# A change to a kernel

A Trainium2 kernel in raw Bass. Each change is traced through the code before it is run; then its result is given, and at the end why.

## The inputs

From the reference program:

~~~python
D_MODEL = 1024
BATCH = 1
SEQ = 512
DEPTH = 2
N_MIXERS = 2
N_A = (DEPTH + 1) // 2
N_B = DEPTH // 2
MLA_HEADS = 16
MLA_Q_RANK = 512
MLA_KV_RANK = 256
MLA_NOPE = 64
MLA_ROPE = 32
MLA_V = 64
MLA_IN = MLA_Q_RANK + MLA_KV_RANK + MLA_ROPE
DSA_HEADS = 16
DSA_KV_HEADS = 4
DSA_GROUP = DSA_HEADS // DSA_KV_HEADS
DSA_HEAD_DIM = 64
IDX_HEADS = 8
IDX_DIM = 64
TOPK_MAX = 256
DSA_IN = (DSA_HEADS * DSA_HEAD_DIM + 2 * DSA_KV_HEADS * DSA_HEAD_DIM
          + IDX_HEADS * IDX_DIM + IDX_DIM + IDX_HEADS)
MEM_LEN = 256
XA_HEADS = 4
XA_HEAD_DIM = D_MODEL // XA_HEADS
FFN_HIDDEN = -(-8 * D_MODEL // (3 * 256)) * 256
REL_BUCKETS = 32
REL_MAX_DIST = 128
Q_BLOCK = 128
ROPE_BASE = 10000.0
LN_EPS = 1e-5
RMS_EPS = 1e-6
ALPHA = (2 * DEPTH) ** 0.25
BETA = (8 * DEPTH) ** -0.25
gather_rows = jax.vmap(lambda table, idx: table[idx])
DEPTH_2 = 1
ATTN_W = D_MODEL // 2
N_ATTN_HEADS = 8
HEAD_DIM = ATTN_W // N_ATTN_HEADS
POOL_W = D_MODEL - ATTN_W
D_FF = 2816
CONV_W = 3
def setup_inputs(seed=0):
    out = dict(first_inputs(seed))
    for name, value in second_inputs(seed + 1).items():
        if name != "x":
            out[name + "_2"] = value
    return out
def setup_inputs(seed=0):
    import zlib
    import numpy as np
    out = dict(_drawn_inputs(seed))
    spreads = {}
    factors = {'mla_q_norm': 8.0,
     'mla_kv_norm': 8.0,
     'norm1_g_2': 8.0,
     'norm2_g_2': 8.0,
     'pool_scale_2': 3.237,
     'ffn_conv_b_2': 8.0,
     'final_g_2': 2.878}
    for name, (base, spread) in spreads.items():
        noise = np.random.default_rng([zlib.crc32(name.encode()), seed]).standard_normal(out[name].shape)
        drawn = base * np.exp(spread * noise) if base else spread * noise
        out[name] = __import__('jax').numpy.asarray(drawn.astype(out[name].dtype))
    for name, factor in factors.items():
        out[name] = (out[name] * factor).astype(out[name].dtype)
    return out
~~~

## The kernel

This version passes the check below. Parts that the changes do not touch are left out, as marked.

~~~python
from contextlib import ExitStack
import numpy as np
import concourse.bass as bass
from concourse import mybir
ALU = mybir.AluOpType
ACT = mybir.ActivationFunctionType
F32 = mybir.dt.float32
F32R = mybir.dt.float32r
BF16 = mybir.dt.bfloat16
I32 = mybir.dt.int32
P = 128
S, D, MEM = 512, 1024, 256
DC = D // P
NQ = S // P
# ... lines 15 to 17 left out
QRANK, KVRANK, NOPE, ROPE, HEADS = 512, 256, 64, 32, 16
# ... lines 19 to 28 left out
UW = 2048
# ... lines 30 to 39 left out
UNIT0, TILE0, UNITS, TILES = {}, {}, {}, {}
# ... lines 41 to 50 left out
STEP0 = {"mla": 4, "xa0": 68, "dsa": 84, "xa1": 148, "fox": 164}
# ... lines 52 to 55 left out
HALF = [slice(0, S // 2), slice(S // 2, S)]
# ... lines 57 to 81 left out
K_ID, K_PERM, K_ONES, K_CM, K_CNT = 0, 128, 256, 384, 896
K_FREQ, K_THR = 960, 961
K_SEL = 968
K_FOLD = 1224
K_N = 1256
# ... lines 87 to 115 left out
def build_program(nc, A, consts, out):
    ctx = ExitStack()
    with ctx:
        def sem(name):
            return ctx.enter_context(nc.semaphore(name))
# ... lines 121 to 125 left out
        def at(name, shape, offset, dt=F32):
            return nc.alloc_sbuf_tensor_at(name, shape, dt, offset=offset)
# ... lines 128 to 137 left out
        KC = keep("KC", [P, K_N])
# ... lines 139 to 151 left out
        region = top[0]
        XH = keep("XH", [P, DC, S], F32R)
        XL = keep("XL", [P, DC, S], F32R)
        arena = top[0]
        assert arena + 104 * 1024 <= end, (arena, end)
        KB = 1024
        IDN = KC[:, K_ID:K_ID + P]
        PERM = KC[:, K_PERM:K_PERM + P]
        ONES = KC[:, K_ONES:K_ONES + P]
        FOLD = KC[:, K_FOLD:K_FOLD + 32]
        SEL = [KC[:, K_SEL + P * h:K_SEL + P * h + P] for h in range(2)]
        def cm(qb):
            return KC[:, K_CM + S - P - P * qb:K_CM + S]
# ... lines 165 to 213 left out
        BI = at("BI", [P, HEADS, 1280], arena + 24 * KB)
        QI = at("QI", [P, 4, S], arena + 24 * KB)
        KI = at("KI", [P, S], arena + 32 * KB)
        RL = at("RL", [P, 2, S], arena + 34 * KB)
        VD = at("VD", [P, NQ, 256], arena + 40 * KB)
        SC = at("SC", [P, 1280], arena + 44 * KB)
        KP = at("KP", [P, 2, S], arena + 49 * KB)
        PB_D = at("PB_D", [P, 4, S], region)
# ... lines 222 to 229 stand in the diff
        DEL = at("DEL", [P, 2, 3, 4 * HEADS], region + 11 * KB, BF16)
        PI = at("PI", [P, S], arena + 56 * KB, I32)
        PK = at("PK", [P, S], arena + 58 * KB)
        PKE = at("PKE", [P, 2, P], arena + 60 * KB)
        RB = at("RB", [P, 3, HEADS], arena + 61 * KB)
        DW = at("DW", [P, 2, 4, HEADS], arena + 62 * KB)
        DB = at("DB", [P, 2, 3, HEADS], arena + 63 * KB, BF16)
        DE = at("DE", [P, 2, 3, 4 * HEADS], arena + 64 * KB, BF16)
# ... lines 238 to 253 left out
        bank = [ctx.enter_context(nc.psum_tensor(f"bank{i}", [P, 512], F32)) for i in range(8)]
# ... lines 255 to 258 left out
        tile_ready = sem("tile_ready")
# ... lines 260 to 297 left out
        max_done = sem("max_done")
        negmax_done = sem("negmax_done")
        exp_done = sem("exp_done")
        rsum_done = sem("rsum_done")
        probs_ready = sem("probs_ready")
        turned = sem("turned")
        pt_done = sem("pt_done")
        av_done = sem("av_done")
        rope_key = sem("rope_key")
        head_staged = [sem(f"head_staged{hh}") for hh in range(4)]
# ... lines 308 to 314 stand in the diff
        even_hi = sem("even_hi")
        even_split = sem("even_split")
        idx_ready = sem("idx_ready")
        idx_relu = sem("idx_relu")
        idx_acc = sem("idx_acc")
        topk = [sem(f"topk{qb}") for qb in range(NQ)]
        masked_step = sem("masked_step")
        rel_in = sem("rel_in")
# ... lines 323 to 328 left out
        rel_step = sem("rel_step")
# ... lines 330 to 333 left out
        offsets_done = sem("offsets_done")
        bias_free = sem("bias_free")
# ... lines 336 to 375 left out
        REL_N = 6 + 3 + 2 * (6 + 1 + 4) + 2
        BIAS_CREDIT = 8
# ... lines 378 to 381 left out
        BOFF = [0, 128, 384, 768]
        AXX = mybir.AxisListType.X
        PBUF = {"mla": PB_M, "xa0": PB_X, "xa1": PB_X, "dsa": PB_D, "fox": PB_F}
        PTB = {"mla": PT_M, "xa0": PT_X, "xa1": PT_X, "dsa": PT_D, "fox": PT_F}
# ... lines 386 to 389 left out
        def head_rows(hh):
            return slice(64 * (hh % 2), 64 * (hh % 2) + 64)
        EVEN0 = {"mla_o": 1, "fox_o": 1 + HEADS // 2}
        W_HALF = [slice(0, UW // 2), slice(UW // 2, UW)]
        SHARED = {"ln1": UNIT0["xa_o0"] + 5, "ln2": UNIT0["ffn_down0"] + 12,
# ... lines 395 to 402 left out
        def wide(w, c0):
            wv = chunks(w)
            def unit(i, raw):
                r = raw.rearrange("p (c n) -> p c n", n=256)
                cols = bass.ds(i * 256 + c0, 256)
                return [(r[:, 0:4], wv[:, 0:4, cols]), (r[:, 4:8], wv[:, 4:8, cols])]
# ... lines 409 to 467 left out
        def _(sp):
            sp.dma_start(IDN, consts[:, K_ID:K_ID + P]).then_inc(id_in, 16)
# ... lines 470 to 472 left out
            def load_constants():
                rest = K_ID + P
                sp.dma_start(KC[:, rest:], consts[:, rest:K_N]).then_inc(small_in, 16)
                sp.dma_start(KROT[:, :, :],
                             consts[:, K_REP:K_ALL].rearrange("p (k n) -> p k n", n=P)).then_inc(small_in, 16)
            def load(name, i, j):
# ... lines 479 to 484 left out
                for dst, part in parts:
                    sp.dma_start(dst, part).then_inc(w_loaded[slot], 16)
            def mla_staging():
# ... lines 488 to 493 left out
                def group(g, first):
                    for hh in range(4):
                        lo = NOPE * (hh % 2)
                        if not first:
                            sp.wait_ge(logits_ready, g * 16 + (STEP0["mla"] - 16 + 4 * hh + 4))
# ... lines 499 to 502 left out
                        if hh % 2:
                            if not first:
                                sp.wait_ge(av_done, g * 16 + (STEP0["mla"] - 16 + 4 * hh + 4))
                            pair = hh // 2
                            sp.dma_start(V_M[:, :, P * pair:P * pair + P],
                                         VM[:, :, bass.ds(g * 256 + P * pair, P)]).then_inc(values_staged[pair], 16)
# ... lines 509 to 544 left out
                def at(d):
                    q, r = divmod(lag + i + d, steps)
                    return it + q, r
# ... lines 548 to 567 left out
        def split_hi(act, u, par, wait):
            act.wait_ge(w_loaded[par], wait[2])
            if wait[0] is not None:
                act.wait_ge(wait[0], wait[1])
            nc.scalar.activation(WH[:, par, :], RAW[:, par, :], ACT.Copy).then_inc(w_hi, 1)
        def split_lo(dve, u, par):
            dve.wait_ge(w_hi, u + 1)
            nc.vector.tensor_tensor(WL[:, par, :], RAW[:, par, :], f32(WH[:, par, :]),
                                    ALU.subtract).then_inc(w_split, 1)
        def next_hi(act, name, i, j, used, count):
# ... lines 578 to 580 left out
            par = (UNIT0[name] + j) % 2
# ... lines 582 to 589 left out
        def _(pe):
# ... lines 591 to 651 left out
            def half_means(name, rows_ready):
                sem_z, last = rows_ready
                idx = int(name[2:])
                for h in range(2):
                    to = bank[4 + 2 * h][:, HALF[h]]
# ... lines 657 to 666 left out
            def half_squares(name, h):
                to = bank[5 + 2 * h][:, HALF[h]]
# ... lines 669 to 672 left out
            def gate_squares(h):
                to = bank[5 + 2 * h][:, HALF[h]]
# ... lines 675 to 677 left out
                nc.tensor.matmul(to, ONES, half_square(DC - 1, h), start=False, stop=True).then_inc(half_var, 1)
            def in_halves(name, xs, fill, amid=None):
                t = TILE0[name]
                slots = [(UNIT0[name] + u) % 2 for u in range(2)]
                for h in range(2):
                    for u in range(2):
# ... lines 684 to 688 left out
                        for c in range(DC):
# ... lines 690 to 694 left out
                            for k in range(2):
                                wh, wl = w[k][c]
                                to = bank[(t + 2 * u + k) % 4][:, HALF[h]]
# ... lines 698 to 734 left out
            def x_squares(h):
                to = bank[5 + 2 * h][:, HALF[h]]
# ... lines 737 to 750 left out
            def attention(name, groups, heads, logits, av, o_free, staged):
# ... lines 752 to 754 left out
                def do_logits(g, i):
                    staged("qk", g, i)
                    pe.wait_ge(max_done, g * steps + (s0 + (i // 2 * 2 - 2 if xa else i - 3)))
# ... lines 758 to 943 left out
            def down_stage(f):
                name = f"ffn_down{f}"
                def unit(i, j, first, last):
# ... lines 947 to 949 left out
                    for n in (6, 7, 0, 1, 2, 3, 4, 5) if first else range(DC):
# ... lines 951 to 953 left out
                        for c in range(2):
                            x = i * 2 + c
                            w = [h[:, slot, D * c + P * n:D * c + P * n + P] for h in (WH, WL)]
                            hh, hl = HH[:, bass.ds(x, 1), :], HL[:, bass.ds(x, 1), :]
# ... lines 958 to 964 left out
                with pe.Fori(0, 4) as pair:
# ... lines 966 to 976 left out
            def row_tiles(tiles0, cols, n):
                for k in range(NQ):
# ... lines 979 to 981 left out
                    three(bank[t % 4][:, 0:n], cols, x, weights_first=False).then_inc(tile_ready, 1)
# ... lines 983 to 990 left out
            nidx = slice(64, 64 + IDXH)
            for k in range(NQ):
                mm = nc.tensor.transpose(bank[(t + 1) % 4][:, IDXH * k:IDXH * k + IDXH], KP[nidx, 0, P * k:P * k + P],
                                         KC[nidx, K_ID + 64:K_ID + 64 + IDXH])
# ... lines 995 to 1008 left out
            for i in range(4):
                wait_unit("dsa_q", i)
                slot = (UNIT0["dsa_q"] + i) % 2
                for k in range(2):
# ... lines 1013 to 1018 left out
                    for n, cols in enumerate(HALF):
                        for c in range(DC):
                            (wh, wl), (xh, xl) = w[c], xpairs()[c]
                            for m, (a, b) in enumerate(((wh, xh), (wh, xl), (wl, xh))):
                                mm = nc.tensor.matmul(bank[t % 4][:, cols], a, b[:, cols], start=(n == 0 and c == 0 and m == 0),
                                                      stop=(n == 1 and c == DC - 1 and m == 2))
                            if n == 1 and c == DC - 1:
                                mm.then_inc(tile_ready, 1)
                            if c % 2:
                                index_score(IDXH * (2 * i + k) + 4 * n + c // 2)
            wait_unit("dsa_k", 0)
            slot = UNIT0["dsa_k"] % 2
            for k in range(2):
                t = TILE0["dsa_k"] + k
# ... lines 1033 to 1038 stand in the diff
                tile_start(t)
                nc.tensor.matmul(bank[t % 4][:, :], SEL[k % 2], KP[:, k // 2, :], start=True, stop=True).then_inc(tile_ready, 1)
            pe.wait_ge(rel_step, REL_N)
            pe.wait_ge(tile_free, TILE0["dsa_o"])
# ... lines 1043 to 1048 stand in the diff
                    if by_act:
                        pe.wait_ge(steps_act, kg2 * 4 + (8 * kb + 2 * par + k // 4 + 1))
                    elif kb < 3:
                        pe.wait_ge(steps_dve, kg2 * 12 + (24 * kb + 6 * par + k - k // 4))
# ... lines 1053 to 1062 stand in the diff
                    for par in range(2):
                        bias_group(kb, kg2, par)
            def dsa_logits(g, i, b):
                hh, qb = divmod(i, 4)
                w = P * qb + P
                return nc.tensor.matmul(b[:, 0:w], QD[:, hh // 2, P * qb:P * qb + P], K_D[:, hh % 2, 0:w],
                                        start=True, stop=True)
            def dsa_staged(what, g, i):
# ... lines 1071 to 1075 left out
            def dsa_values(hh, kb):
                left = 64 * (hh // 4) if hh % 2 == 0 else 64 * ((hh // 4 - 1) % 4)
                return VK[:, kb, left:left + P]
            pe.wait_ge(keys_padded, 2)
            pe.wait_ge(bias_free, BIAS_CREDIT + 40)
            attention("dsa", 1, 16, dsa_logits, head_av("dsa", dsa_values), dsa_o_free, dsa_staged)
# ... lines 1082 to 1107 left out
            def fox_logits(g, i, b):
                hh, qb = divmod(i, 4)
# ... lines 1110 to 1121 left out
            def turn_block(to, b, right):
                for k in range(4):
                    mm = nc.tensor.transpose(to[:, P * k:P * k + P], GX[:, 4 * right + k, P * b:P * b + P], IDN)
# ... lines 1125 to 1143 left out
        def _(act):
# ... lines 1145 to 1215 left out
            def attention(name, groups, heads, scale, out_tile, after=None):
# ... lines 1217 to 1219 left out
                def exps(g, i):
                    w = MEM if xa else P * (i % 4) + P
                    if scale is None:
                        act.wait_ge(max_done, g * steps + (s0 + i + 1))
# ... lines 1224 to 1250 left out
            def head_hi(g, hh):
                r = head_rows(hh)
                copy(XH[r, bass.ds(g * 2 + hh // 2, 1), :], bank[6 + hh % 2][r, :]).then_inc(x_hi if hh % 2 else even_hi, 1)
# ... lines 1254 to 1343 left out
            def mod_load(m):
                if not isinstance(m, int) or m > 0:
                    act.wait_ge(mod_step, m * MOD_S - 3)
                act.dma_start(MB[:, :, :], mod_wv[:, :, bass.ds(m * P, P)]).then_inc(mod_loaded, 16)
            def cross_attention(layer, stage):
# ... lines 1349 to 1376 left out
                def queries(i, j):
                    for k in range(2):
                        act.wait_ge(tile_ready, i * 2 + (TILE0[q] + k + 1))
                        copy(QX[:, bass.ds(i * 2 + k, 1), :], bank[(TILE0[q] + 2 * j + k) % 4][:, :]).then_inc(tile_free, 1)
# ... lines 1381 to 1387 left out
            def hidden(f):
                name = f"ffn_in{f}"
                def unit(i, j):
# ... lines 1391 to 1402 left out
                    else:
                        for n, b in enumerate((b0, b1)):
# ... lines 1405 to 1407 left out
                            nc.scalar.activation((SG, HF)[n][:, j, :], b[:, :], ACT.Identity,
                                                 scale=COL[:, bass.ds(i + w2, 1)],
                                                 bias=COL[:, bass.ds(i + cb, 1)]).then_inc(tap_done, 1)
# ... lines 1411 to 1415 left out
                    copy(HH[:, bass.ds(i, 1), :], HF[:, j, :]).then_inc(hid_hi, 1)
# ... lines 1417 to 1469 left out
            act.wait_ge(tile_free, TILE0["dsa_v"] + 4)
# ... lines 1471 to 1476 left out
            act.sem_inc(bias_free, BIAS_CREDIT)
            act.wait_ge(v_moved, 1)
            act.wait_ge(rel_step, REL_N)
            act.wait_ge(offsets_done, 1)
# ... lines 1481 to 1486 left out
            def bias_out(kb, kg2, par):
                act.wait_ge(step_used, kg2 * 16 + (32 * kb + 8 * par + 8 + 8))
                for qb in range(kb, NQ):
                    src = bank[4 * par + qb][:, :].rearrange("q (k h) -> q h k", h=HEADS)
                    k0 = kg2 * 64 + (32 * par + P * kb + BOFF[qb])
                    copy(BI[:, :, bass.ds(k0, 32)], src).then_inc(bias_free, 1)
# ... lines 1493 to 1506 left out
            for c in range(DC):
                act.wait_ge(o_copied, 2 + HEADS)
                if c == 0:
                    act.wait_ge(av_done, STEP0["dsa"] + 64)
# ... lines 1511 to 1616 left out
        def _(dve):
# ... lines 1618 to 1625 left out
            for c in range(DC):
                dve.wait_ge(x_upper, c + 1)
                nc.vector.tensor_tensor(XL[:, c, :], bank[c][:, :], f32(XH[:, c, :]), ALU.subtract).then_inc(x_split, 1)
# ... lines 1629 to 1645 left out
            for k in range(2):
                nc.vector.tensor_scalar(TRN[:, :], ANG[:, :], float(1 / two_pi), 0.25 * k, ALU.mult, ALU.add).then_inc(turns_dve, 1)
                dve.wait_ge(turns_dve, 6 * k + 1)
                nc.vector.tensor_scalar(TRN[:, :], TRN[:, :], magic, None, ALU.add).then_inc(turns_dve, 1)
                dve.wait_ge(turns_dve, 6 * k + 2)
                nc.vector.tensor_scalar(TRN[:, :], TRN[:, :], -magic, None, ALU.add).then_inc(turns_dve, 1)
                dve.wait_ge(turns_dve, 6 * k + 3)
                nc.vector.scalar_tensor_tensor(out=RT[:, k, :], in0=TRN[:, :], scalar=-c1, in1=ANG[:, :],
                                               op0=ALU.mult, op1=ALU.add).then_inc(turns_dve, 1)
# ... lines 1655 to 1657 left out
                nc.vector.scalar_tensor_tensor(out=RT[:, k, :], in0=TRN[:, :], scalar=-c2, in1=RT[:, k, :],
                                               op0=ALU.mult, op1=ALU.add).then_inc(turns_dve, 1)
                dve.wait_ge(turns_dve, 6 * k + 5)
                nc.vector.scalar_tensor_tensor(out=RT[:, k, :], in0=TRN[:, :], scalar=-c3, in1=RT[:, k, :],
                                               op0=ALU.mult, op1=ALU.add).then_inc(turns_dve, 1)
# ... lines 1663 to 1672 left out
            def rank_lows(cs, count):
                for n, c in enumerate(cs):
                    dve.wait_ge(c_affine, count + 2 * n + 2)
                    nc.vector.tensor_tensor(CL[:, c, :], CR[:, c, :], f32(CH[:, c, :]), ALU.subtract).then_inc(c_split, 1)
            def rope(r):
# ... lines 1678 to 1682 left out
                nc.vector.tensor_tensor(KR[:, :] if r == 0 else x, RP[:, 0, :], RP[:, 1, :], ALU.add).then_inc(rope_dve, 1)
# ... lines 1684 to 1699 left out
            def attention(name, groups, heads, scale, bias, out_tile, before=None):
# ... lines 1701 to 1703 left out
                def maxima(g, i):
# ... lines 1705 to 1711 left out
                    nc.vector.tensor_tensor_reduce(pb, logits_bank(name, i)[:, 0:w], in1, -scale if negated else 1.0,
                                                   -TAKEN if negated else TAKEN, ALU.add, ALU.min if negated else ALU.max,
                                                   MX[:, i % 4:i % 4 + 1]).then_inc(max_done, 1)
                def negate(g, i):
                    if name != "mla":
                        return
                    dve.wait_ge(max_done, g * steps + (s0 + i + 1))
# ... lines 1719 to 1747 left out
            def o_lo(fill, hi0):
                def out_tile(g, k):
                    dve.wait_ge(x_hi, hi0 + k + 1)
                    nc.vector.tensor_tensor(XL[:, k, :], bank[4 + k % 4][:, :], f32(XH[:, k, :]),
                                            ALU.subtract).then_inc(x_split, 1)
                return out_tile
            def head_lo(fill, hi0):
                def out_tile(g, hh):
# ... lines 1756 to 1760 left out
                    nc.vector.tensor_tensor(XL[r, pair, :], bank[6 + hh % 2][r, :], f32(XH[r, pair, :]),
                                            ALU.subtract).then_inc(x_split if hh % 2 else even_split, 1)
# ... lines 1763 to 1766 left out
            def proj_units(stage, gain=None, split_last=True, between=None):
                def unit(i, j):
                    for k in range(2):
# ... lines 1770 to 1785 left out
                        elif gain is None:
                            nc.vector.scalar_tensor_tensor(out=ZB[:, c, :], in0=XT[:, c, :], scalar=ALPHA, in1=b[:, :],
                                                           op0=ALU.mult, op1=ALU.add).then_inc(tile_free, 1)
                        else:
                            nc.vector.scalar_tensor_tensor(out=XT[:, c, :], in0=b[:, :],
                                                           scalar=MODC[:, bass.ds(i * 2 + (gain + k), 1)], in1=XT[:, c, :],
                                                           op0=ALU.mult, op1=ALU.add).then_inc(tile_free, 1)
# ... lines 1793 to 1798 left out
            def norm(name, src, mean_bank, ready, last_lo=None):
                k = NORM_I[name]
                if mean_bank is not None:
                    dve.wait_ge(mean_ready, k + 1)
                    for c in range(DC):
                        dve.wait_ge(*ready(c))
                        nc.vector.tensor_tensor(ZB[:, c, :], ZB[:, c, :], mean_bank[:, :], ALU.subtract).then_inc(centred, 1)
# ... lines 1806 to 1809 left out
            def half_centre(name, ready, h):
                dve.wait_ge(half_mean, CENTRED[name, h] + 1)
                for c in range(DC):
                    dve.wait_ge(*ready(c))
                    z = ZB[:, c, HALF[h]]
                    nc.vector.tensor_tensor(z, z, bank[4 + 2 * h][:, HALF[h]], ALU.subtract).then_inc(half_centred, 1)
            def shared_lo(name):
                u, cols = SHARED[name], W_HALF[0]
                dve.wait_ge(w_hi, u + 1)
                dve.wait_ge(w_part, SHARED_N[name])
                nc.vector.tensor_tensor(WL[:, u % 2, cols], RAW[:, u % 2, cols], f32(WH[:, u % 2, cols]),
                                        ALU.subtract).then_inc(w_split, 1)
# ... lines 1822 to 1824 left out
            def half_low(name, h, src, c):
                dve.wait_ge(half_hi, 8 * SPLIT[name, h] + c + 1)
                nc.vector.tensor_tensor(XL[:, c, HALF[h]], src[:, c, HALF[h]], f32(XH[:, c, HALF[h]]),
                                        ALU.subtract).then_inc(half_split, 1)
# ... lines 1829 to 1846 left out
            def low(fill, src, c):
                dve.wait_ge(x_hi, c + (x_hi0(fill) + 1))
                tile = bass.ds(c, 1)
                nc.vector.tensor_tensor(XL[:, tile, :], src[:, tile, :], f32(XH[:, tile, :]),
                                        ALU.subtract).then_inc(x_split, 1)
# ... lines 1852 to 1857 left out
            def mod_products(m, n):
# ... lines 1859 to 1871 left out
                nc.vector.tensor_tensor(ACC[:, 0, :], ACC[:, 0, :], ACC[:, 1, :], ALU.add).then_inc(mod_step, 1)
# ... lines 1873 to 1875 left out
                nc.vector.tensor_reduce(MODP[:, bass.ds(n, 1), :], ACCT[:, :].rearrange("p (b r) -> p b r", r=32),
                                        AXX, ALU.add).then_inc(mod_step, 1)
            def cross_attention(layer, stage):
                def memory_lows(i):
                    for n in range(4) if i == 2 else ():
                        dve.wait_ge(m_hi, 4 * layer + n + 1)
                        nc.vector.tensor_tensor(ML[:, 2 * n:2 * n + 2, :],
                                                bank[4 + n][:, :].rearrange("p (c m) -> p c m", m=MEM),
                                                f32(MH[:, 2 * n:2 * n + 2, :]), ALU.subtract).then_inc(m_split, 1)
# ... lines 1885 to 1899 left out
            def mod_columns(f):
# ... lines 1901 to 1903 left out
                nc.vector.tensor_tensor(MODC[:, m], bank[5][:, S // 2:S // 2 + MOD_N], COL[:, b + MOD_N * f:b + MOD_N * f + MOD_N],
                                        ALU.add).then_inc(mod_out, 1)
            def hidden(f):
                name = f"ffn_in{f}"
                def unit(i, j):
# ... lines 1909 to 1917 left out
                    else:
                        for n, b in enumerate((b0, b1)):
                            y = (SG, HF)[n]
                            dve.wait_ge(tap_done, i * 2 + (n + 1))
                            for m, tap in enumerate(("conv_w1", "conv_w0")):
# ... lines 1923 to 1925 left out
                                nc.vector.scalar_tensor_tensor(
                                    out=y[:, j, s:S], in0=b[:, 0:S - s], scalar=COL[:, bass.ds(i + (COLS[tap] + FC * n), 1)],
                                    in1=y[:, j, s:S], op0=ALU.mult, op1=ALU.add).then_inc(conv_acc, 1)
# ... lines 1929 to 1934 left out
                    nc.vector.tensor_tensor(HL[:, bass.ds(i, 1), :], HF[:, j, :], f32(HH[:, bass.ds(i, 1), :]),
                                            ALU.subtract).then_inc(hid_split, 1)
# ... lines 1937 to 1945 left out
                with dve.Fori(0, 4) as pair:
# ... lines 1947 to 1949 left out
                for c in range(DC):
                    dve.wait_ge(y_ready, DC * f + c + 1)
                    if f < 2 and c == DC - 1:
                        for h, cols in enumerate(HALF):
                            nc.vector.scalar_tensor_tensor(out=ZB[:, c, cols], in0=XT[:, c, cols], scalar=ALPHA,
                                                           in1=bank[c][:, cols], op0=ALU.mult,
                                                           op1=ALU.add).then_inc(y_free if h else half_in, 1)
                    elif f < 2:
                        nc.vector.scalar_tensor_tensor(out=ZB[:, c, :], in0=XT[:, c, :], scalar=ALPHA, in1=bank[c][:, :],
                                                       op0=ALU.mult, op1=ALU.add).then_inc(y_free, 1)
                        if c < 4:
                            cols = slice(UW // 4 * c, UW // 4 * c + UW // 4)
                            dve.wait_ge(w_hi, opening + 1)
                            ins = nc.vector.tensor_tensor(WL[:, opening % 2, cols], RAW[:, opening % 2, cols],
                                                          f32(WH[:, opening % 2, cols]), ALU.subtract)
                            if c == 3:
                                ins.then_inc(w_split, 1)
                    else:
                        nc.vector.scalar_tensor_tensor(out=XT[:, c, :], in0=bank[c][:, :], scalar=MODC[:, 40 + c:41 + c],
                                                       in1=XT[:, c, :], op0=ALU.mult, op1=ALU.add).then_inc(y_free, 1)
# ... lines 1970 to 1981 left out
            def rows_of(buf, qb):
                return buf[:, BOFF[qb]:BOFF[qb] + P * qb + P]
# ... lines 1984 to 1995 left out
            for i in range(NQ * IDXH):
                qb, h = NQ - 1 - i // IDXH, i % IDXH
                w = P * qb + P
                sc = SC[:, BOFF[qb]:BOFF[qb] + w]
                dve.wait_ge(idx_relu, i + 1)
                if h == 0:
                    nc.vector.scalar_tensor_tensor(out=sc, in0=RL[:, i % 2, 0:w], scalar=WIX[:, qb, h:h + 1], in1=cm(qb),
                                                   op0=ALU.mult, op1=ALU.add).then_inc(idx_acc, 1)
                else:
                    dve.wait_ge(idx_acc, i)
                    nc.vector.scalar_tensor_tensor(out=sc, in0=RL[:, i % 2, 0:w], scalar=WIX[:, qb, h:h + 1], in1=sc,
                                                   op0=ALU.mult, op1=ALU.add).then_inc(idx_acc, 1)
                if qb < NQ - 1:
                    if h == 0:
                        dve.wait_ge(idx_acc, i)
                    top(3 if qb == 2 or h % 2 == 0 else 2)
            dve.wait_ge(idx_acc, NQ * IDXH)
            while min(n_top[1:]) < TOPK // 4:
# ... lines 2014 to 2028 stand in the diff
            def steps(kb, step, k):
                dve.wait_ge(step_used, step + 1)
                nc.vector.tensor_scalar(ST[:, k % 8, P * kb:S], PQ[:, P * kb:S], PKS[:, 0, bass.ds(step, 1)], None,
                                        ALU.is_ge).then_inc(steps_dve, 1)
            for kb in range(3):
                with dve.Fori(0, 2) as kg2:
                    for k in range(16):
                        if k % 4:
                            steps(kb, kg2 * 16 + (32 * kb + k), k)
            with dve.Fori(0, 2) as kg2:
# ... lines 2039 to 2046 stand in the diff
                    nc.vector.tensor_copy(K_D[rows, h, :], KD[rows, g, :]).then_inc(keys_copied, 1)
            def dsa_before(g, i):
                if i % 16 == 12 and i < 48:
                    dve.wait_ge(logits_ready, STEP0["dsa"] + i + 4)
                    dsa_keys(i // 16 + 1)
            dve.wait_ge(tile_free, TILE0["dsa_o"])
# ... lines 2053 to 2058 stand in the diff
            next_lo(dve, "dsa_v", 0, 0)
            cross_attention(1, "dsa_o")
            hidden(1)
            def mod_gains():
                mod_columns(1)
                dve.wait_ge(mod_out, 2)
                for gain, sc, g in ((G1, 8, "norm1"), (G2, 32, "norm2")):
                    nc.vector.scalar_tensor_tensor(out=gain[:, :], in0=MODC[:, sc:sc + 8], scalar=1.0,
                                                   in1=COL[:, COLS[g]:COLS[g] + 8], op0=ALU.add,
# ... lines 2068 to 2089 left out
            nc.vector.scalar_tensor_tensor(out=FG[:, 2, :], in0=FG[:, 0, :], scalar=0.0, in1=FG[:, 1, :],
                                           op0=ALU.min, op1=ALU.subtract).then_inc(f_dve, 1)
# ... lines 2092 to 2094 left out
            nc.vector.tensor_tensor_scan(FG[:, 3, :], FG[:, 1, :], FG[:, 2, :], 0.0, ALU.mult, ALU.add).then_inc(f_dve, 2)
# ... lines 2096 to 2100 left out
            for g, w in enumerate(WINDOWS):
# ... lines 2102 to 2106 left out
                for d in range(g + 1):
# ... lines 2108 to 2110 left out
                    pool(nc.vector.tensor_tensor(dst[:, s:S], src[:, s:S], src[:, 0:S - s], ALU.add))
                    src = dst
                pool(nc.vector.tensor_tensor(PW[:, 0, 0:16], src[:, 0:16], KC[:, K_CNT + 16 * g:K_CNT + 16 * g + 16], ALU.mult))
                nc.vector.tensor_tensor(PW[:, 0, 0:16], PW[:, 0, 0:16], u[:, 0:16], ALU.subtract)
                pool(nc.vector.scalar_tensor_tensor(out=PW[:, 0, 16:S], in0=src[:, 16:S], scalar=1.0 / w, in1=u[:, 16:S],
                                                    op0=ALU.mult, op1=ALU.subtract))
                dve.wait_ge(pool_hi, g + 1)
                nc.vector.tensor_tensor(PLL[:, g, :], PW[:, 0, :], f32(PLH[:, g, :]), ALU.subtract).then_inc(pool_split, 1)
                next_lo(dve, "fox_qk", g, g)
            heads = slice(0, FOXH)
            dve.wait_ge(f_dve, 4)
            nc.vector.tensor_scalar(FG[heads, 0, :], FG[heads, 3, :], 8.0, None, ALU.mult).then_inc(f_dve, 1)
            for k in range(3):
# ... lines 2124 to 2126 left out
                if k < 2:
                    nc.vector.tensor_tensor(FG[heads, k + 1, :], FG[heads, k, :], F3[heads, 0, k, :],
                                            ALU.subtract).then_inc(f_dve, 1)
# ... lines 2130 to 2132 left out
            for g in range(4):
                dve.wait_ge(x_hi, x_hi0("fox_o") + g + 1)
                nc.vector.tensor_tensor(XL[:, 4 + g, :], UF[:, g, :], f32(XH[:, 4 + g, :]), ALU.subtract).then_inc(x_split, 1)
            next_lo(dve, "fox_pool", 0, 0)
            attention("fox", 1, 8, 0.125, lambda g, i: cm(i % 4), head_lo("fox_o", x_hi0("fox_o") + 4))
            proj_units("fox_o", gain=16, split_last=False)
            u = UNIT0["fox_o"] + 5
            for h, cols in enumerate(W_HALF):
# ... lines 2141 to 2144 left out
                ins = nc.vector.tensor_tensor(WL[:, u % 2, cols], RAW[:, u % 2, cols], f32(WH[:, u % 2, cols]), ALU.subtract)
# ... lines 2146 to 2155 left out
        def _(pool):
            nc.gpsimd.memset(RAW[:, 1, DC * P:], 0.0).then_inc(slot_cleared, 1)
            pool.dma_start(POSI[:, :], A["positions"].broadcast_to((P, S))).then_inc(pos_in, 16)
# ... lines 2159 to 2178 left out
            for c in range(DC):
                pool.wait_ge(x_split, FILL0["x0"] + c + 1)
                nc.gpsimd.tensor_tensor(XT[:, c, :], f32(XH[:, c, :]), f32(XL[:, c, :]), ALU.add).then_inc(x_kept, 1)
            def mean_sum(idx, tile):
                for c in range(1, MEAN_TILES[idx]):
# ... lines 2184 to 2186 left out
                    nc.gpsimd.tensor_tensor(ZS[:, :], ZB[:, 0, :] if c == 1 else ZS[:, :], ZB[:, c, :],
                                            ALU.add).then_inc(z_summed, 1)
# ... lines 2189 to 2192 left out
            def shared_lo(name):
                u, cols = SHARED[name], W_HALF[1]
                pool.wait_ge(w_hi, u + 1)
                nc.gpsimd.tensor_tensor(WL[:, u % 2, cols], RAW[:, u % 2, cols], f32(WH[:, u % 2, cols]),
                                        ALU.subtract).then_inc(w_part, 1)
# ... lines 2198 to 2201 left out
            def cross_attention(layer):
# ... lines 2203 to 2207 left out
                for c in range(1, DC):
# ... lines 2209 to 2211 left out
                    nc.gpsimd.tensor_tensor(ZS[:, :], SQ[:, 0, :] if c == 1 else ZS[:, :], SQ[:, c % 4, :],
                                            ALU.add).then_inc(sq_summed, 2 if c == 1 else 1)
# ... lines 2214 to 2217 left out
            pool.wait_ge(av_done, STEP0["mla"] + 64)
# ... lines 2219 to 2224 left out
            pool.dma_start(PI[:, :], A["positions"].broadcast_to((P, S))).then_inc(rel_in, 16)
# ... lines 2226 to 2234 left out
            def rel(ins):
                n_rel[0] += 1
                ins.then_inc(rel_step, 1)
                pool.wait_ge(rel_step, n_rel[0])
            rel(nc.gpsimd.tensor_copy(PK[:, :], PI[:, :]))
            quarter = [slice(BUCKETS * j, BUCKETS * j + BUCKETS) for j in range(4)]
            for j in range(4):
                rel(nc.gpsimd.tensor_copy(PKE[quarter[j], 0, :], PK[quarter[j], :].rearrange("p (s j) -> p j s", j=4)[:, j, :]))
            rel(nc.gpsimd.tensor_scalar(PKE[:, 1, :], PKE[:, 0, :], -1.0, 0.5, ALU.mult, ALU.add))
            rel(nc.gpsimd.tensor_tensor(DW[:, 0, 0, :], RB[:, 0, :], RB[:, 1, :], ALU.subtract))
            rel(nc.gpsimd.tensor_tensor(DW[:, 1, 0, :], DW[:, 0, 0, :], RB[:, 2, :], ALU.add))
            rel(nc.gpsimd.tensor_scalar(DW[:, 1, 0, :], DW[:, 1, 0, :], 0.5, None, ALU.mult))
            for v in range(2):
                for k in range(3):
                    rel(nc.gpsimd.tensor_copy(DB[:, v, k, :], DW[:, v, k, :]))
                    rel(nc.gpsimd.tensor_tensor(DW[:, v, k + 1, :], DW[:, v, k, :], DB[:, v, k, :], ALU.subtract))
                rel(nc.gpsimd.memset(DE[:, v, :, :], 0.0))
                for j in range(4):
                    rel(nc.gpsimd.tensor_copy(DE[quarter[j], v, :, HEADS * j:HEADS * j + HEADS], DB[quarter[j], v, :, :]))
            for name, n in (("dsa_q", 4), ("dsa_k", 1)):
                for i in range(n):
                    u = UNIT0[name] + i + 2
                    pool.wait_ge(w_split, u)
# ... lines 2258 to 2284 stand in the diff
            shared_lo("ln5")
            for h in range(2):
                for c in X_SQUARES["pool"]:
                    pool.wait_ge(half_affine, affine_step("ln5", h, c))
                    x = XT[:, c, HALF[h]]
                    nc.gpsimd.tensor_tensor(half_square(c, h), x, x, ALU.mult).then_inc(x_squared["pool"], 1)
                half_highs("rms1", h, ZB)
# ... lines 2292 to 2305 left out
            for c in range(1, DC - 1):
# ... lines 2307 to 2309 left out
                nc.gpsimd.tensor_tensor(ZS[:, :], SQ2[0][:, 0, :] if c == 1 else ZS[:, :], SQ2[c // 4][:, c % 4, :],
                                        ALU.add).then_inc(gate_summed, 1)
# ... lines 2312 to 2315 left out
            for cols, done in zip(W_HALF, (w_upper, w_hi)):
                nc.gpsimd.tensor_copy(WH[:, u % 2, cols], RAW[:, u % 2, cols]).then_inc(done, 1)
            for h in range(2):
                half_highs("rms2", h, ZB)
            for c in range(1, DC - 1):
# ... lines 2321 to 2323 left out
                nc.gpsimd.tensor_tensor(ZS[:, :], SQT[:, 0, :] if c == 1 else ZS[:, :], SQT[:, c, :],
                                        ALU.add).then_inc(end_summed, 1)
# ... lines 2326 to 2345 left out
~~~

## The check

Each version is built for the chip and then run in the instruction-level simulator with its race detector on. The run must end, and the outputs must be finite and agree with the reference within bounds. A version can fail by a data race, a semaphore race, a deadlock, NaN or inf, wrong values, a read of memory that it has not written, or a refusal by the build. The simulator fills memory that was never written with NaN and refuses most reads of bytes that still belong to an earlier tile.

## Change 1, to the kernel above

~~~diff
--- before.py
+++ after.py
@@ -222,8 +222,9 @@
         PT_D = at("PT_D", [P, 2, S], region + 8 * KB)
         K_D = at("K_D", [P, 2, S], region + 12 * KB)
         VK = at("VK", [P, NQ, 320], region + 18 * KB)
-        BB = at("BB", [P, 2, S], region + 28 * KB)
-        MK = at("MK", [P, 1280], region + 23 * KB)
+        MKT = at("MKT", [P, 1280], region + 28 * KB, BF16)
+        SPREAD = at("SPREAD", [P, P, HEADS], region + 14 * KB, BF16)
+        MK = at("MK", [P, 1280], arena + 96 * KB)
         ST = at("ST", [P, 8, S], region, BF16)
         PQ = at("PQ", [P, S], region + 8 * KB)
         PKS = at("PKS", [P, 2, P], region + 10 * KB)
@@ -308,7 +309,8 @@
         keys_copied = sem("keys_copied")
         keys_padded = sem("keys_padded")
         values_staged = [sem(f"values_staged{pair}") for pair in range(2)]
-        bias_staged = sem("bias_staged")
+        mask_turned = sem("mask_turned")
+        mask_laid = sem("mask_laid")
         gates_set = sem("gates_set")
         gates_in = sem("gates_in")
         o_copied = sem("o_copied")
@@ -1033,6 +1035,13 @@
                 tile_start(t)
                 three(bank[t % 4][:, :], wcols(slot, 256, P * k, P * k + P), xpairs()).then_inc(tile_ready, 1)
             wait_unit("dsa_v", 0)
+            pe.wait_ge(masked_step, 2 * NQ)
+            for qb in range(NQ):
+                for kb in range(qb + 1):
+                    n = BOFF[qb] // P + kb
+                    mm = nc.tensor.transpose(bank[4 + n // 4][:, P * (n % 4):P * (n % 4) + P],
+                                             MK[:, P * n:P * n + P], IDN)
+            mm.then_inc(mask_turned, 1)
             row_tiles(TILE0["dsa_v"], wcols(UNIT0["dsa_v"] % 2, 256, 0, 256), 256)
             for k in range(4):
                 t = TILE0["dsa_k2"] + k
@@ -1043,6 +1052,8 @@
             def bias_group(kb, kg2, par):
                 n = NQ - kb
                 done = sum(4 * (NQ - b) for b in range(kb))
+                if kb == 0:
+                    pe.wait_ge(mask_laid, 4)
                 pe.wait_ge(bias_free, kg2 * 2 * n + (BIAS_CREDIT + done + (par - 1) * n))
                 for k in range(8):
                     by_act = kb < 3 and k % 4 == 0
@@ -1053,10 +1064,13 @@
                     else:
                         pe.wait_ge(steps_dve, kg2 * 16 + (72 + 8 * par + k + 1))
                     for qb in range(kb, NQ):
+                        to = bank[4 * par + qb][:, 64 * k:64 * k + 64]
+                        n = BOFF[qb] // P + kb
+                        nc.tensor.matmul(to, MKT[:, P * n:P * n + P], SPREAD[:, bass.ds(kg2 * 64 + (32 * par + 4 * k), 4), :],
+                                         start=True, stop=False)
                         for part in range(3):
-                            mm = nc.tensor.matmul(bank[4 * par + qb][:, 64 * k:64 * k + 64],
-                                                  ST[:, k, P * qb:P * qb + P], DEL[:, int(by_act), part, :],
-                                                  start=(part == 0), stop=(part == 2))
+                            mm = nc.tensor.matmul(to, ST[:, k, P * qb:P * qb + P], DEL[:, int(by_act), part, :],
+                                                  start=False, stop=(part == 2))
                     mm.then_inc(step_used, 1)
             for kb in range(NQ):
                 with pe.Fori(0, 2) as kg2:
@@ -2014,15 +2028,19 @@
                 for qb in (1, 2, 3):
                     if n_top[qb] < TOPK // 4:
                         top(qb)
-            dve.wait_ge(tile_ready, TILE0["dsa_v"] + 4)
-            dve.wait_ge(rel_step, REL_N - 2)
-            nc.vector.tensor_scalar(PQ[:, :], PK[:, :], KC[:, K_THR:K_THR + 1], None, ALU.subtract).then_inc(offsets_done, 1)
             nc.vector.tensor_copy(MK[:, 0:P], cm(0)).then_inc(masked_step, 1)
             for qb in range(1, NQ):
                 dve.wait_ge(topk[qb], TOPK // 4)
                 nc.vector.tensor_scalar(rows_of(MK, qb), rows_of(SC, qb), TAKEN / 2, NEG, ALU.is_gt,
                                         ALU.mult).then_inc(masked_step, 1)
-            dve.wait_ge(masked_step, NQ)
+            dve.wait_ge(tile_ready, TILE0["dsa_v"] + 4)
+            dve.wait_ge(rel_step, REL_N - 2)
+            nc.vector.tensor_scalar(PQ[:, :], PK[:, :], KC[:, K_THR:K_THR + 1], None, ALU.subtract).then_inc(offsets_done, 1)
+            dve.wait_ge(mask_turned, 1)
+            for n in range(3):
+                w = min(S, 1280 - S * n)
+                nc.vector.tensor_copy(MKT[:, S * n:S * n + w], bank[4 + n][:, 0:w]).then_inc(mask_laid, 1)
+            dve.wait_ge(mask_laid, 3)
             dve.sem_inc(scores_moved, 1)
             dve.wait_ge(rel_step, REL_N)
             dve.wait_ge(offsets_done, 1)
@@ -2039,8 +2057,8 @@
                 for k in range(16):
                     steps(3, kg2 * 16 + (96 + k), k)
             def dsa_bias(g, i):
-                dve.wait_ge(bias_staged, g * 16 + (i + 1))
-                return BB[:, i % 2, 0:P * (i % 4) + P]
+                hh, qb = divmod(i, 4)
+                return BI[:, hh, BOFF[qb]:BOFF[qb] + P * qb + P]
             def dsa_keys(g):
                 for h in range(2):
                     rows = slice(64 * h, 64 * h + 64)
@@ -2053,6 +2071,7 @@
             for h in range(2):
                 nc.vector.memset(K_D[64 - 64 * h:128 - 64 * h, h, :], 0.0).then_inc(keys_padded, 1)
             dsa_keys(0)
+            dve.wait_ge(bias_free, BIAS_CREDIT + 40)
             attention("dsa", 1, 16, 1.0, dsa_bias, None, dsa_before)
             lows("dsa_o", QD)
             dve.wait_ge(w_split, UNIT0["dsa_v"] + 2)
@@ -2258,27 +2277,15 @@
                     pool.wait_ge(w_hi, u + 1)
                     nc.gpsimd.tensor_tensor(WL[:, u % 2, :], RAW[:, u % 2, :], f32(WH[:, u % 2, :]),
                                             ALU.subtract).then_inc(w_split, 1)
+            pool.wait_ge(masked_step, NQ)
+            for qb in range(NQ):
+                m = MK[:, BOFF[qb]:BOFF[qb] + P * qb + P]
+                nc.gpsimd.tensor_tensor(m, m, cm(qb), ALU.add).then_inc(masked_step, 1)
             pool.wait_ge(tile_ready, TILE0["dsa_v"] + 4)
             rel(nc.gpsimd.tensor_copy(PKS[:, :, :], PKE[:, :, :]))
             rel(nc.gpsimd.tensor_copy(DEL[:, :, :, :], DE[:, :, :, :]))
             assert n_rel[0] == REL_N
-            def mask(qb):
-                return MK[:, BOFF[qb]:BOFF[qb] + P * qb + P]
-            pool.wait_ge(masked_step, NQ)
-            for qb in range(1, NQ):
-                nc.gpsimd.tensor_tensor(mask(qb), mask(qb), cm(qb), ALU.add).then_inc(masked_step, 1)
-            pool.wait_ge(masked_step, 2 * NQ - 1)
-            pool.wait_ge(bias_free, BIAS_CREDIT + 40)
-            def dsa_group(g):
-                for i in range(16):
-                    hh, qb = divmod(i, 4)
-                    w = P * qb + P
-                    pool.wait_ge(max_done, g * 16 + (STEP0["dsa"] + i - 1))
-                    cols = slice(BOFF[qb], BOFF[qb] + w)
-                    nc.gpsimd.tensor_tensor(BB[:, i % 2, 0:w], BI[:, bass.ds(g * 4 + hh, 1), cols], MK[:, cols],
-                                            ALU.add).then_inc(bias_staged, 1)
-            with pool.Fori(0, 4) as g:
-                dsa_group(g)
+            nc.gpsimd.tensor_copy(SPREAD[:, :, :], IDN.unsqueeze(2).broadcast_to((P, P, HEADS))).then_inc(mask_laid, 1)
             pool.wait_ge(av_done, STEP0["dsa"] + 64)
             cross_attention(1)
             down_sum(5, 1)
~~~

### Trace

1. The diff, hunk by hunk.
 - Buffers: BB goes. MKT (bf16, 2.5 KiB at region+28) and SPREAD (bf16, 4 KiB at region+14) arrive. MK moves from region+23 to arena+96, 5 KiB.
 - Semaphores: `bias_staged` goes; `mask_turned` and `mask_laid` arrive.
 - PE before dsa_v: wait `masked_step` 8, then ten transposes of MK into banks 4 to 6.
 - `bias_group`: a wait on `mask_laid` 4, and one MKT×SPREAD matmul opening each 64-column group.
 - DVE: the MK writes move ahead of the dsa_v wait; three copies of banks 4 to 6 into MKT; `wait_ge(mask_laid, 3)` replaces `wait_ge(masked_step, NQ)`.
 - `dsa_bias` reads BI directly, behind a `bias_free` wait of BIAS_CREDIT+40.
 - Pool: the mask additions now cover qb 0 to 3 and come earlier; SPREAD is built with an increment of `mask_laid`; the BB loop goes.

2. Do the new placements collide? XH and XL are 16 KiB each from `region`, so region+0..32 holds them until the dsa_v matmuls end. The DVE writes MKT after `dve.wait_ge(tile_ready, TILE0["dsa_v"] + 4)`, and Pool writes SPREAD after the same wait. MK no longer lies there, so writing it earlier does not touch XH or XL. Other owners of arena+96..101 are in lines left out, except BI.

3. BI is 16·1280·4 = 80 KiB from arena+24, ending at arena+104, so MK shares bytes with heads 14 and 15. `bias_out` writes BI after `step_used`, which comes from bias matmuls. Those follow the transposes on PE, whose matmuls complete in program order, as the Trainium skill's TensorE page states. MK has been read by then.

4. SPREAD spans region+14..18, and K_D spans region+12..16. K_D[:, 1, :] therefore covers SPREAD columns j = 0..63 (32 bytes each). Can the DVE memset K_D while PE still reads SPREAD? DVE step 127 waits `step_used` 128. The ACT formula (16 for the first eight completed steps) implies an opening credit of 8, so 120 PE steps, numbers 0 to 119, are complete. Steps 112 to 127 are kb=3, kg2=1, reading j = 64 + 32·par + 4·k, at least 64, hence region+16 and above. Steps 96 to 111, the last with j below 64, are complete. No overlap remains, and VK begins at region+18.

5. Mask arithmetic. qb starts at block 0, 1, 3, 6, so n runs 0 to 9: four blocks in bank 4, four in bank 5, two in bank 6. The DVE copies 512, 512 and 1280−1024 = 256 columns. MKT block n is [key, query]; SPREAD is the identity with each column repeated 16 times. The product at (query, 16j+h) is the mask of key j for every head, matching `"q (k h) -> q h k"`. Indices: first 0..3, a middle trip (kg2=0, par=1, k=3) 44..47, last 64+32+28 = 124..127. Both operands are bf16 and the output is fp32. Unmasked keys receive 0, so bf16 rounding touches only large negatives. Block 0 gets cm(0) twice, as large a negative as other masked entries already carried.

6. Accumulation: the mask matmul has `start=True`, and the three DEL parts have `start=False`. The next k clears the bank's bits but its columns are disjoint and the earlier group is closed. The sum is right.

7. PSUM conflicts. The transposes need banks 4 to 6 free of index scores. `masked_step` 8 follows all four MK writes, hence the finished top-k and the last `idx_relu`. While the DVE reads banks 4 to 6, PE uses `bank[t % 4]`, 0 to 3, for dsa_v and dsa_k2. Bias matmuls write those banks only after `mask_laid` 4, which needs all three copies and SPREAD.

8. Could the new PE wait deadlock? PE waits for Pool's four additions; Pool waits for DVE's four increments, now ahead of the DVE's dsa_v wait. Pool first finishes its dsa_q and dsa_k weight splits, which need `w_hi` from ACT. ACT's order between dsa_k and dsa_v is left out; the printed lines show no cycle.

9. `masked_step`: DVE gives 1 to 4, and Pool adds 5 to 8 only after waiting for 4. Those are in a chain, so each threshold has one meaning.

10. `mask_laid`: who increments it? DVE, three times, one per MKT copy; Pool, once, at `nc.gpsimd.tensor_copy(SPREAD...).then_inc(mask_laid, 1)`. Waits are PE at 4 and DVE at 3. The PE wait takes the whole total and is sound. For the DVE wait: does anything order Pool's increment after it? Pool's chain is `tile_ready` dsa_v+4, two `rel` copies, SPREAD. None waits on `mask_turned`, `mask_laid`, `scores_moved` or anything the DVE does after its masks. Conversely, the DVE waits `rel_step` REL_N only after the `mask_laid` wait, and that would not cover SPREAD either.

11. So value 3 has two meanings: copies 0, 1, 2; or copies 0, 1 plus SPREAD, with the 256-column copy still in flight. The DVE would then do `dve.sem_inc(scores_moved, 1)` without its last copy complete. Data is probably safe, since PE still needs 4. The semaphore itself is racy: an increment from Pool is unordered with a wait that it can satisfy. On likely timing DVE finishes first, as SPREAD is 2048 elements per partition, but nothing makes that so.

12. The removed DVE wait on `masked_step` is covered: `mask_turned` follows PE's wait for 8. The removed BB loop's BI guard, `bias_free` BIAS_CREDIT+40, reappears on the DVE: 4·(4+3+2+1) = 40 increments. `attention("dsa", 1, 16, ...)` runs i = 0..63 statically, so hh = i//4 reaches 15.

13. Weighing: mask arithmetic, the K_D overlap and the PSUM use close. The unclosed fault is `dve.wait_ge(mask_laid, 3)` against Pool's unordered increment, present on every schedule as an ordering gap. The forecast is a semaphore race; the remaining doubt is whether a benign timing goes unreported.

Verdict before the run: it fails with a semaphore race (chance of passing: 18 in 100).

### Result

The version failed with a semaphore race.

~~~text
SemaphoreRace: DVE (I-18157) waits for semaphore $165 mask_laid >= 3, which can be met by DVE (I-18153) (incremented it to 1), DVE (I-18154) (incremented it to 2), DVE (I-18155) (incremented it to 3) and also by DVE (I-18153) (incremented it to 1), DVE (I-18154) (incremented it to 2), Pool (I-20962) (incremented it to 4): on hardware the wait may pass after either.
~~~

## Trying a fix

Steps 10 and 11 found this fault. $165 is `mask_laid`: DVE I-18153 to I-18155 are the MKT copies, and Pool I-20962 is the SPREAD copy, which can replace the third. Counting all four in the DVE's wait removes the ambiguity without another semaphore.

~~~diff
--- before.py
+++ after.py
@@ -2041,5 +2041,5 @@
                 w = min(S, 1280 - S * n)
                 nc.vector.tensor_copy(MKT[:, S * n:S * n + w], bank[4 + n][:, 0:w]).then_inc(mask_laid, 1)
-            dve.wait_ge(mask_laid, 3)
+            dve.wait_ge(mask_laid, 4)
             dve.sem_inc(scores_moved, 1)
             dve.wait_ge(rel_step, REL_N)
~~~

Four is the whole total of `mask_laid`, so only the three copies together with SPREAD can satisfy either wait. Pool reaches SPREAD without needing `scores_moved` or any later DVE work; its `tile_ready` wait is one that the DVE has also passed, so the printed lines show no new cycle. The remaining doubt is a fault that the race hid, most likely another owner of arena+96 or region+14 in left-out lines. Chance of passing: 84 in 100.

The patched version passed the check.

The check reported no second fault behind the race in the simulator; the patched version was not run on a chip. The patch cures the fault but adds more order than needed: `scores_moved` and the DVE steps now also wait for SPREAD. The forecast's doubt about other owners of arena+96 or region+14 was a guess at left-out lines.

## Why change 1 failed

For a wait for at least a count, an increment outside the counted set is safe when it is ordered after the wait or after the counted increments. Pool's SPREAD increment was ordered after neither.

Before the change `dve.wait_ge(masked_step, NQ)` stood here. Pool incremented that semaphore too, but only after its own wait for NQ, so its increments followed the four counted ones.

On a chip the wait could pass early and fire `dve.sem_inc(scores_moved, 1)`. The printed readers of MKT and writers of bank 6 are held by PE's wait for 4, but the waiters on `scores_moved` are not printed, so damage to data is unclear and not run.

The trace in hindsight. The forecast was right. Steps 10 and 11 decide the case, and both hold. Step 11's guess that the DVE finishes first agrees with "incremented it to 4" for Pool, and the doubt in step 13 is settled: the benign order is reported all the same. Step 2 (other owners of arena+96), step 8 (ACT's order) and step 5 (the sizes of the negatives) rested on left-out lines; the patched version keeps those parts and completes with values in bounds, in the simulator only. Step 11's "Data is probably safe" is not settled.

To carry over. When a change lets two producers increment one semaphore, check every wait below the full total: unless the other producer's increment is ordered after that wait or after the increments it counts, the wait has two meanings if that increment can replace a counted one. Such a wait can be mended by counting the full total, by giving each producer its own semaphore, or by adding one of the two missing orders.
